# A change to a kernel

A Trainium2 kernel in Tile. Each change is traced through the code before it is run; then its result is given, and at the end why.

## The inputs

From the reference program:

~~~python
D_MODEL = 1024
BATCH = 1
SEQ = 256
DEPTH = 2
CHUNK = 64
N_A = DEPTH // 2
N_B = DEPTH - N_A
N_DENSE = (DEPTH + 1) // 2
N_MOE = DEPTH // 2
GMLP_CHUNK = 128
A_FFN = 6 * D_MODEL
A_HALF = A_FFN // 2
A_GROUPS = 8
A_GROUP_DIM = A_HALF // A_GROUPS
B_HEAD_DIM = 64
B_HEADS = D_MODEL // B_HEAD_DIM
Q_BLOCK = 128
D_FF = ((8 * D_MODEL // 3 + 255) // 256) * 256
N_EXPERTS = 8
TOP_K = 2
D_EXPERT = 7 * D_MODEL // 2
RMS_EPS = 1e-6
NEG_INF = -1e30
DEPTH_2 = 1
MIX_WIDTH = D_MODEL
ATT_HEADS = 8
ATT_HEAD_DIM = 64
ATT_W = ATT_HEADS * ATT_HEAD_DIM
ROPE_DIM = ATT_HEAD_DIM // 4
ROPE_THETA = 500000.0
MOBA_BLOCK = 256
MOBA_TOPK = 3
Q_BLOCK_2 = 64
MLSTM_HEADS = 4
MLSTM_QK_DIM = 64
MLSTM_V_DIM = 128
ML_QK_W = MLSTM_HEADS * MLSTM_QK_DIM
ML_V_W = MLSTM_HEADS * MLSTM_V_DIM
MLSTM_CHUNK = 64
D_FF_2 = 4 * D_MODEL
EPS = 1e-6
IN_SPLITS = (ATT_W, ATT_W, ATT_W, ML_QK_W, ML_QK_W, ML_V_W, ML_V_W, MLSTM_HEADS, MLSTM_HEADS)
_drawn_inputs = setup_inputs
def setup_inputs(seed=0):
    out = dict(first_inputs(seed))
    for name, value in second_inputs(seed + 1).items():
        if name != "x":
            out[name + "_2"] = value
    return out
def setup_inputs(seed=0):
    import zlib
    import numpy as np
    out = dict(_drawn_inputs(seed))
    spreads = {}
    factors = {'kv_norm_g': 8.0,
     'kv_b_f': 2.775,
     'k_norm_g': 2.831,
     'b_norm_g': 3.402,
     'q_norm_g': 8.0,
     'b_igate_2': 64.0,
     'g_mlstm_out_2': 66.917,
     'g_mix_post_2': 54.525,
     'g_mlp_pre_2': 55.826,
     'g_mlp_post_2': 84.64,
     'm_norm_g': 4.067}
    for name, (base, spread) in spreads.items():
        noise = np.random.default_rng([zlib.crc32(name.encode()), seed]).standard_normal(out[name].shape)
        drawn = base * np.exp(spread * noise) if base else spread * noise
        out[name] = __import__('jax').numpy.asarray(drawn.astype(out[name].dtype))
    for name, factor in factors.items():
        out[name] = (out[name] * factor).astype(out[name].dtype)
    return out
~~~

## The kernel

This version passes the check below. Parts that the changes do not touch are left out, as marked.

~~~python
import math
from contextlib import ExitStack
from fractions import Fraction
import numpy as np
import concourse.bass as bass
import concourse.tile as tile
from concourse import mybir
from concourse._compat import with_exitstack
F32 = mybir.dt.float32
F32R = mybir.dt.float32r
I32 = mybir.dt.int32
AF = mybir.ActivationFunctionType
OP = mybir.AluOpType
AX = mybir.AxisListType
D = 1024
KD = D // 128
NT = 2
# ... lines 18 to 23 left out
CAP = 96
# ... lines 25 to 32 left out
):
    nc = tc.nc
    ACT, DVE, PE, POOL = nc.scalar, nc.vector, nc.tensor, nc.gpsimd
    const = ctx.enter_context(tc.tile_pool(name="const", bufs=1))
    small = ctx.enter_context(tc.tile_pool(name="small", bufs=4))
    comm = ctx.enter_context(tc.tile_pool(name="comm", bufs=2))
    wp = ctx.enter_context(tc.tile_pool(name="wp", bufs=3))
# ... lines 40 to 42 left out
    def pi():
        return ps_i.tile([128, 512], F32, name="pi")
    def pt():
        return ps_t.tile([128, 512], F32, name="pt")
    def po():
        return ps_o.tile([128, 512], F32, name="po")
# ... lines 49 to 51 left out
    h = [const.tile([128, D], F32, name=f"h{t}") for t in range(NT)]
    def load_h(t):
        nc.sync.dma_start(h[t], x[0, t * 128:(t + 1) * 128, :])
    g_a = comm.tile([128, D], F32, name="gb")
# ... lines 56 to 61 left out
    first = small.tile([128, 1], F32, name="first", bufs=1)
    ACT.activation(first, ident[:, 0:1], AF.Square)
    POOL.affine_select(ident, ident, pattern=[[1, 128]], compare_op=OP.is_equal, fill=0.0,
                       base=0, channel_multiplier=-1)
    tri = const.tile([128, 128], F32, name="tri")
    POOL.memset(tri, 1.0)
    POOL.affine_select(tri, tri, pattern=[[1, 128]], compare_op=OP.is_ge, fill=0.0,
                       base=0, channel_multiplier=-1)
# ... lines 70 to 73 left out
    POOL.affine_select(maskb, maskb, pattern=[[-1, 128]], compare_op=OP.is_ge,
                       fill=NEG, base=0, channel_multiplier=1)
# ... lines 76 to 85 left out
    def rsqrt(ss, n, inv_d, out=None):
        v = small.tile([128, 32], F32, name="rs_v", bufs=2)[:, :n]
        w = small.tile([128, 32], F32, name="rs_w", bufs=2)[:, :n]
        i = small.tile([128, 32], I32, name="rs_i", bufs=2)[:, :n]
        t = small.tile([128, 32], F32, name="rs_t", bufs=2)[:, :n]
        y = small.tile([128, 32], F32, name="rs_y")[:, :n] if out is None else out
# ... lines 92 to 94 left out
        DVE.tensor_scalar(i, v.bitcast(I32), 1, None, op0=OP.logical_shift_right)
# ... lines 96 to 105 left out
        DVE.scalar_tensor_tensor(y, t, 2.38924456, y, op0=OP.add, op1=OP.mult)
        vyy(v)
        DVE.scalar_tensor_tensor(t, t, -10.0 / 3.0, t, op0=OP.add, op1=OP.mult)
        DVE.scalar_tensor_tensor(y, t, 5.0, y, op0=OP.add, op1=OP.mult)
        return y
    def log_sigmoid(dst, src, shape):
        def tmp(nm):
            return small.tile([128, 32], F32, name=nm, bufs=1)[:, :shape]
        a, e, s, s2, p = tmp("ls_a"), tmp("ls_e"), tmp("ls_s"), tmp("ls_s2"), tmp("ls_p")
        DVE.scalar_tensor_tensor(a, src, -1.0, src, op0=OP.mult, op1=OP.max)
        ACT.activation(e, a, AF.Exp, scale=-1.0)
        DVE.tensor_scalar(s, e, 2.0, None, op0=OP.add)
# ... lines 118 to 125 left out
        DVE.tensor_scalar(a, src, 0.0, None, op0=OP.min)
        DVE.tensor_sub(dst, a, p)
    class Unit:
        def __init__(self, K, N, pieces, kk=None, lazy=False, pool=None, spare=None):
            self.K, self.N, self.pieces, self.pool = K, N, pieces, pool
            self.raws, self.parts, self.done, self.k, self.at, self.ring = [], [], 0, 0, 0, []
            self.kk = 1024 // N if pool is not None or spare is not None else kk or 2048 // N
            while self.k < K and spare != []:
                self.load(spare.pop(0) if spare else None)
            if not lazy:
                self.split()
        def load(self, spare=None):
            N, k0 = self.N, self.k
            k1 = self.k = min(self.K, k0 + self.kk)
            if self.pool is not None:
                raw = comm.tile([128, 1024], F32, name="xn")
            elif spare is not None:
                sp, tag, bufs = spare
                raw = sp.tile([128, 1024], F32, name=tag, bufs=bufs)
            else:
                raw = wp.tile([128, 2048], F32, name="raw", bufs=raw_bufs)
            view = raw[:, :(k1 - k0) * N].rearrange("p (k n) -> p k n", n=N)
            for n0, n1, src in self.pieces:
                queue = nc.sync if self.pool is None else POOL
                queue.dma_start(view[:, :, n0:n1],
                                src[128 * k0:128 * k1, :].rearrange("(k p) n -> p k n", p=128))
            self.raws.append((raw, (k1 - k0) * N))
            self.ring.append(self.pool is None and spare is None)
        def split(self, one=1.0, after=0, sub=DVE):
# ... lines 155 to 160 left out
            for raw, w in self.raws[self.done:]:
                view = raw[:, :w].rearrange("p (k n) -> p k n", n=self.N)
                nk = w // self.N
                for k0 in range(0, nk, ks):
                    k1 = min(nk, k0 + ks)
                    if self.pool is not None:
                        hi = self.pool.tile([128, 1024], F32R, name="yhi", bufs=1)
# ... lines 168 to 171 left out
                    m = (k1 - k0) * self.N
                    hi, lo = (a[:, :m].rearrange("p (k n) -> p k n", n=self.N) for a in (hi, lo))
                    split(hi, lo, view[:, k0:k1], sub, one if len(self.parts) >= after else 1.0)
                    self.parts += [(hi[:, k], lo[:, k]) for k in range(k1 - k0)]
# ... lines 176 to 198 left out
    def proj(ps, xT, unit, K=KD):
        hi, lo = xT
        for k in range(K):
            PE.matmul(ps, hi[:, k, :], unit.hi(k), start=(k == 0), stop=False)
            PE.matmul(ps, hi[:, k, :], unit.lo(k), start=False, stop=False)
            PE.matmul(ps, lo[:, k, :], unit.hi(k), start=False, stop=(k == K - 1))
    def outproj(o, zT, unit, K, first, last, u0=0, mid=None):
        hi, lo = zT
        for ns in ((0,), (1,)) if last else ((0, 1),):
            if ns == (1,) and mid is not None:
                mid()
            for k in range(K):
                st, sp = first and k == 0, last and k == K - 1
                for n in ns:
                    c = slice(n * 512, n * 512 + 512)
                    PE.matmul(o[n], hi[:, k, :], unit.hi(u0 + k)[:, c], start=st, stop=False)
# ... lines 215 to 218 left out
    def transpose_split(hi, lo, src, K):
        for k0 in range(0, K, 4):
            kn = min(4, K - k0)
            p = pt().rearrange("p (k n) -> p k n", k=4)
            for k in range(kn):
                PE.transpose(p[:, k, :], src[:, (k0 + k) * 128:(k0 + k + 1) * 128], ident)
            split(hi[:, k0:k0 + kn, :], lo[:, k0:k0 + kn, :], p[:, :kn, :])
    def transpose_steps(hi, lo, src, K, bank):
        p, n = [], src.shape[0]
        def step(k):
            if k == 0:
                p.append(bank().rearrange("p (k n) -> p k n", k=4))
# ... lines 231 to 234 left out
    def run(steps):
        for f in steps:
            f()
    def gain(src_row, eng=None):
        g = comm.tile([128, D], F32, name="gb")
        bcast_row(g, src_row, eng)
        return g
    def ones_after(x):
        one = small.tile([128, 1], F32, name="one_after", bufs=2)
        DVE.tensor_scalar(one, x, 0.0, 1.0, op0=OP.mult, op1=OP.add)
        return one
    rstd = [None, None]
    def scaled(t, g, o=None, f=None):
        hg = comm.tile([128, D], F32, name="xn")
# ... lines 249 to 256 left out
    def scaled_T(hg):
        hi = comm.tile([128, KD, 128], F32R, name="xThi")
        lo = comm.tile([128, KD, 128], F32R, name="xTlo")
        transpose_split(hi, lo, hg, KD)
        return hi, lo
    def row_rstd(t, scr=None, both=False):
        if t == 0:
            rstd[0] = small.tile([128, NT], F32, name="rstd", bufs=3)
            rstd[1] = small.tile([128, NT], F32, name="rsum", bufs=2)
        scr = comm.tile([128, D], F32, name="xn") if scr is None else scr
        ts = slice(t, t + 1)
        ACT.activation(scr, h[t], AF.Square, accum_out=rstd[1][:, ts])
        if both:
            ts = slice(0, NT)
        if not both or t == NT - 1:
            rsqrt(rstd[1][:, ts], ts.stop - ts.start, 1.0 / D, rstd[0][:, ts])
    def rs(t):
        return rstd[0][:, t:t + 1]
    def prep(t, g, o=None, f=None, both=False):
        xT = scaled_T(scaled(t, g, o, f))
        row_rstd(t, both=both)
# ... lines 278 to 281 left out
    with tc.tile_pool(name="pa", bufs=2) as pa:
        load_h(1)
        units = [Unit(KD, 512, [(0, 512, a_w_in[0][:, A_HALF:A_HALF + 512])], kk=2, lazy=True)]
        xT = [prep(t, g_a, both=True) for t in range(NT)]
# ... lines 286 to 298 left out
        ssv = small.tile([128, 8, 8], F32, name="rk_gt", bufs=1)[:, 0:NT, 0:6]
        for c in range(6):
            un = units[0] if c == 0 else Unit(
                KD, 512, [(0, 512, a_w_in[0][:, A_HALF + 512 * c:A_HALF + 512 * c + 512])], kk=2 if c == 1 else None)
            for t in range(NT):
                p = pi()
# ... lines 305 to 310 left out
            if c == 1:
                g_f = gain(f_norm_g[0])
                p = pt()
# ... lines 314 to 317 left out
        ssum = small.tile([128, NT], F32, name="ssum")
        DVE.reduce_sum(ssum, ssv, axis=AX.X)
        rv = rsqrt(ssum, NT, 1.0 / A_HALF)
        o = [[po(), po()] for _ in range(NT)]
        prev = None
        def a_unit(g):
            return Unit(3, D, [(0, D, a_w_out[0][384 * g:384 * g + 384, :])])
        for g in range(8):
            c = slice(384 * g, 384 * g + 384)
            un = Unit(KD, 384, [(0, 384, a_w_in[0][:, c])], kk=4)
# ... lines 328 to 330 left out
            for t in range(NT):
                p = pi()
# ... lines 333 to 336 left out
            for t in range(NT):
# ... lines 338 to 341 left out
                p = pt()[:, :384]
# ... lines 343 to 365 left out
    def rotary(pool):
# ... lines 367 to 386 left out
        for _ in range(6):
            sc = Fraction(2) ** (11 - math.floor(math.log2(float(left))))
            part = Fraction(math.floor(left * sc)) / sc
            chunks.append(float(part))
            left -= part
        for part in reversed(chunks):
            for a in (alo, ahi.bitcast(F32)):
                DVE.tensor_scalar(pr, a, part, None, op0=OP.mult)
# ... lines 395 to 398 left out
        ACT.activation(sin[:, :, 0, :], acc, AF.Sin, scale=2.0 * math.pi)
        DVE.scalar_tensor_tensor(acc, acc, -1.0, acc, op0=OP.mult, op1=OP.max)
        DVE.tensor_scalar(acc, acc, -1.0, 0.25, op0=OP.mult, op1=OP.add)
        ACT.activation(cos[:, :, 0, :], acc, AF.Sin, scale=2.0 * math.pi)
    with tc.tile_pool(name="pf", bufs=2) as pf:
        g_b = gain(b_norm_g[0])
        o = [[po(), po()] for _ in range(NT)]
        prev = None
        NJ = D_FF // 256
        def f_unit(j):
            return Unit(2, D, [(0, D, f_w_out[0][256 * j:256 * j + 256, :])])
        for j in range(NJ):
            un = Unit(KD, 512, [(0, 256, f_w_in[0][:, 256 * j:256 * j + 256]),
                                (256, 512, f_w_in[0][:, D_FF + 256 * j:D_FF + 256 * j + 256])])
            zs = []
            for t in range(NT):
                p = pi()
# ... lines 416 to 440 left out
    def av_T(dst, p, ncol):
        q = pt()
# ... lines 443 to 457 left out
    def key_rows(pool, name, w, both):
        wa, wb = w[:, 0], w[:, 1]
        p = pt()[:, :256]
        PE.matmul(p, wa[:, 0, :], tri_ones, start=True, stop=False)
        if both:
# ... lines 463 to 469 left out
    def add_row(dst, r, rows, first):
        PE.matmul(dst, pair[:, r:r + 1].to_broadcast([128, 128]), rows, start=first, stop=True)
    def attention(pool, half, qT, kT, vv, o_dst, cum=None, lg_bufs=6):
        sums = [pool.tile([128, 8], F32, name="rs", bufs=4) for _ in range(NT)]
        ps, lgs, pTs, acc = {}, {}, {}, {}
# ... lines 475 to 478 left out
        def products(b, i):
            keys = 128 * (b + 1)
            for s in range(2):
                ps[b, i + s] = po()
            hs = [range(8)[heads(b, i + s)] for s in range(2)]
            for j in range(512 // keys):
                for s in range(2):
                    hh = hs[s][j]
                    pr = slice(64 * s, 64 * s + 64)
                    PE.matmul(ps[b, i + s][:, j * keys:(j + 1) * keys], qT[pr, hh // 2, 128 * b:128 * b + 128],
                              kT[pr, hh // 2, 0:keys], start=True, stop=cum is None)
                for s in range(2):
                    if cum is not None:
                        add_row(ps[b, i + s][:, j * keys:(j + 1) * keys], 8 * half + hs[s][j],
                                cum[0][:, 0:keys], False)
        def scores(b, i):
# ... lines 495 to 498 left out
            p = ps[b, i]
# ... lines 500 to 502 left out
            mx = small.tile([128, 4], F32, name="mx")[:, :nh]
            nm = small.tile([128, 4], F32, name="nm")[:, :nh]
            DVE.reduce_max(mx, p.rearrange("p (j k) -> p j k", j=nh), axis=AX.X)
# ... lines 506 to 518 left out
        def values(b, i):
            pT = pTs[b, i]
            if b not in acc:
                acc[b] = pi()
# ... lines 523 to 532 left out
    def head_T(dst, src, t, scale):
        n = src.shape[-1] // 128
        p = pt().rearrange("p (k n) -> p k n", k=4)[:, :n, :]
# ... lines 536 to 565 left out
    wr = const.tile([128, KD, 8], F32, name="wr")
    POOL.dma_start(wr, m_w_router[0].rearrange("(k p) e -> p k e", p=128))
    before = const.tile([128, 8, 8], F32, name="before")
    POOL.memset(before, 1.0)
    POOL.affine_select(before, before, pattern=[[1, 8], [-1, 8]], compare_op=OP.is_ge, fill=0.0,
                       base=-1, channel_multiplier=0)
    L = const.tile([128, NT, 8], F32, name="L")
    sel = const.tile([128, NT, 8], F32R, name="sel")
    sel1 = const.tile([128, NT, 8], F32, name="sel1")
    mgs = []
    def route(t, xf):
        for k0 in range(0, KD, 4):
            p = pt().rearrange("p (k n) -> p k n", k=4)
            for k in range(4):
                PE.transpose(p[:, k, :], mgs[t][:, (k0 + k) * 128:(k0 + k + 1) * 128], ident)
            if k0 == 0:
                ACT.activation(xf[:, k0:k0 + 4, :], p, AF.Copy)
            else:
                DVE.tensor_copy(xf[:, k0:k0 + 4, :], p)
        p = pt()[:, :8]
        for k in range(KD):
            PE.matmul(p, xf[:, k, :], wr[:, k, :], start=(k == 0), stop=(k == KD - 1))
        Lt = L[:, t, :]
        DVE.tensor_copy(Lt, p)
        gt, eq = (small.tile([128, 8, 8], F32, name=nm, bufs=1) for nm in ("rk_gt", "rk_eq"))
        rank = small.tile([128, 8], F32, name="rank", bufs=1)
        other, own = Lt[:, None, :].to_broadcast([128, 8, 8]), Lt[:, :, None].to_broadcast([128, 8, 8])
        DVE.tensor_tensor(eq, other, own, op=OP.is_equal)
        DVE.tensor_tensor(gt, other, own, op=OP.is_gt)
        DVE.tensor_mul(eq, eq, before)
        DVE.tensor_add(gt, gt, eq)
        DVE.reduce_sum(rank, gt, axis=AX.X)
        DVE.tensor_scalar(sel[:, t, :], rank, 1.5, None, op0=OP.is_le)
        DVE.tensor_scalar(sel1[:, t, :], rank, 0.5, None, op0=OP.is_le)
        return ones_after(rank[:, 0:1])
    ahead_of_moe = ExitStack()
    wx = ahead_of_moe.enter_context(tc.tile_pool(name="wx", bufs=2))
    with tc.tile_pool(name="pb", bufs=2) as pb:
# ... lines 604 to 607 left out
        def project(un, xT, f, N=512, then=None):
            for t in range(NT):
                p = pi()[:, :N]
# ... lines 611 to 614 left out
        gate = [pb.tile([128, D], F32, name=f"gate{t}", bufs=1) for t in range(NT)]
        for c in range(2):
            project(Unit(KD, 512, [(0, 512, b_w_in[0][:, D + 512 * c:D + 512 * c + 512])]), xT,
                    lambda t, p: ACT.activation(gate[t][:, 512 * c:512 * c + 512], p, AF.Sigmoid, scale=rs(t)))
        def head_norm(dst, nh=8, forget=False):
            c0, w = 16 * forget, 64 * nh
            def f(t, p):
# ... lines 622 to 627 left out
                ss = small.tile([128, 8], F32, name="ssh")[:, :nh]
                DVE.reduce_sum(ss, sq.rearrange("p (j k) -> p j k", j=nh), axis=AX.X)
# ... lines 630 to 634 left out
        def q_unit(c):
            return Unit(KD, 512, [(0, 512, b_w_in[0][:, 512 * c:512 * c + 512])])
        def k_unit(h0, h1):
            if h0 == 0:
                return Unit(KD, 16 + 64 * h1, [(0, 16, kv_w[:, 2 * D:2 * D + 16]),
                                               (16, 16 + 64 * h1, kv_w[:, 0:64 * h1])], kk=4)
            return Unit(KD, 64 * (h1 - h0), [(0, 64 * (h1 - h0), kv_w[:, 64 * h0:64 * h1])], kk=4)
        def v_unit(c):
            return Unit(KD, 512, [(0, 512, kv_w[:, D + 512 * c:D + 512 * c + 512])])
# ... lines 644 to 659 left out
            return lambda t: head_T(kT[:, h0 // 2:h1 // 2], ks[c][t], t, cols[:, 8:9])
        un, nxt = nxt, k_unit(4, 10)
        project(un, xT, head_norm(ks[0], 4, True), 272, q_T(0))
        lf = pb.tile([128, NT, 16], F32, name="lf", bufs=1)
        log_sigmoid(lf.rearrange("p a b -> p (a b)"), fx.rearrange("p a b -> p (a b)"), 32)
        cw = row_weights(pb, 5, lf)
        un, nxt = nxt, k_unit(10, 16)
        project(un, xT, head_norm(ks[1], 6), 384, q_T(1))
        un, nxt = nxt, v_unit(0)
        project(un, xT, head_norm(ks[2], 6), 384, k_T(0, 0, 4))
        cq = pb.tile([128, NT, 16], F32, name="cq", bufs=1)
        p = pt()[:, :32].rearrange("p (t n) -> p t n", t=2)
        PE.matmul(p[:, 0, :], tri, lf[:, 0, :], start=True, stop=True)
        PE.matmul(p[:, 1, :], ones, lf[:, 0, :], start=True, stop=False)
        PE.matmul(p[:, 1, :], tri, lf[:, 1, :], start=False, stop=True)
        DVE.tensor_copy(cq, p)
        crows = key_rows(pb, "crows", cw, False)
        vvs = [[], []]
        def val(c):
            def f(t, p):
                vt = pb.tile([128, 512], F32, name="vt", bufs=4)
                ACT.activation(vt, p, AF.Copy, scale=rs(t))
                vvs[c].append(vt)
            return f
        def o_dst(c):
            def f(b, acc, rc):
                tmp = pb.tile([128, 512], F32, name="qk", bufs=4)
                DVE.tensor_mul(tmp.rearrange("p (j k) -> p j k", j=8), acc, rc)
                gs = gate[b][:, 512 * c:512 * c + 512]
                DVE.tensor_mul(gs, gs, tmp)
            return f
        cum = (crows, cq)
        att = [attention(pb, c, qT[c], kT[:, 4 * c:4 * c + 4], vvs[c], o_dst(c), cum, 5) for c in range(2)]
        un, nxt = nxt, v_unit(1)
        project(un, xT, val(0), then=k_T(1, 4, 10))
        for a in att[0]:
            a[0]()
        project(nxt, xT, val(1), then=k_T(2, 10, 16))
        for a0, a1 in zip(att[0], att[1]):
            a0[1]()
            a1[0]()
            a0[2]()
        def wo_unit(c):
            return Unit(4, D, [(0, D, b_w_out[0][512 * c:512 * c + 512, :])])
        o = [[po(), po()] for _ in range(NT)]
        def end_b(t):
            hg = scaled(t, g_m, o[t])
            mgs.append(hg)
        out_project([gate[t][:, 0:512] for t in range(NT)], wo_unit(0),
                    [gate[t][:, 512:1024] for t in range(NT)], wo_unit(1), o, att[1], end_b,
                    lambda: route(0, comm.tile([128, KD, 128], F32, name="gb")))
    if stop == "B":
        return finish()
    with tc.tile_pool(name="pm", bufs=2) as pm:
        iota = pm.tile([128, 4 * CAP], F32, name="iota", bufs=1)[:, :3 * CAP]
        POOL.iota(iota, pattern=[[1, 3 * CAP]], base=0, channel_multiplier=0, allow_small_or_imprecise_dtypes=True)
        stri = pm.tile([128, 128], F32R, name="stri", bufs=1)
        DVE.tensor_sub(stri, tri, ident)
        def t28(nm):
            return pm.tile([128, NT, 8], F32, name=nm, bufs=1)
        def t2(nm):
# ... lines 721 to 747 stand in the diff
            DVE.reduce_max(m1, L, axis=AX.X)
            DVE.tensor_sub(sel2, sel.bitcast(F32), sel1)
            DVE.tensor_mul(x2, sel2, L)
            DVE.reduce_sum(m2, x2, axis=AX.X)
            e2, w1, w2 = t2("e2"), t2("w1"), t2("w2")
            DVE.tensor_sub(e2, m2, m1)
            DVE.tensor_mul(e2, e2, rstd[0])
            ACT.activation(e2, e2, AF.Exp)
            DVE.tensor_scalar(w1, e2, 1.0, None, op0=OP.add)
            DVE.reciprocal(w1, w1)
            DVE.tensor_mul(w2, w1, e2)
            gates = t28("gates")
            DVE.tensor_mul(sel1, sel1, b28(w1))
            DVE.tensor_mul(sel2, sel2, b28(w2))
            DVE.tensor_add(gates, sel1, sel2)
            return cnti, gates
        def col(a, t, e):
# ... lines 765 to 771 stand in the diff
            for i in range(ne):
                xgh = pm.tile([128, KD, 128], F32R, name="xgh", bufs=3)
                xgl = pm.tile([128, KD, 128], F32R, name="xgl", bufs=3)
                for a in (xgh, xgl):
# ... lines 776 to 803 stand in the diff
            for t in range(NT):
                PE.transpose(q[:CAP, 128 * t:128 * t + 128], oh[:, t, :].bitcast(F32), ident)
            ohT = pm.tile([128, 256], F32R, name="ohT", bufs=2)[:CAP]
            if gate is None:
                DVE.tensor_copy(ohT, q[:CAP, :256])
                return ohT
            for t in range(NT):
                PE.matmul(q[:CAP, 256:257], oh[:, t, :].bitcast(F32), gate(t), start=(t == 0), stop=(t == NT - 1))
            gg = small.tile([128, 4], F32, name="nm")[:CAP, 0:1]
            DVE.tensor_copy(ohT, q[:CAP, :256])
            DVE.tensor_copy(gg, q[:CAP, 256:257])
            return ohT, gg
        def w_in_of(e):
            if isinstance(e, int):
                return m_w_in[0, e]
            return m_w_in[0].rearrange("e d n -> (e d) n")[bass.ds(e * D, D), :]
        def w_out_of(e, c):
            if isinstance(e, int):
                return m_w_out[0, e, 512 * c:512 * c + 512, :]
            return m_w_out[0].rearrange("e d n -> (e d) n")[bass.ds(e * D_EXP + 512 * c, 512), :]
        def unit_in(e, c, s, **kw):
            c0 = D_EXP * s + 512 * c
            return Unit(KD, 512, [(0, 512, w_in_of(e)[:, c0:c0 + 512])], **kw)
        def unit_out(e, c, **kw):
            return Unit(4, D, [(0, D, w_out_of(e, c))], **kw)
        zTs = []
        for i in range(2):
            zTs.append([pm.tile([128, 4, 128], F32R, name=f"{nm}{i}", bufs=1) for nm in ("zh", "zl")])
            for a in zTs[i]:
                POOL.memset(a[:, :, CAP:].bitcast(F32), 0.0)
        def y_tiles():
            yh = pm.tile([128, D], F32R, name="yhi", bufs=1)
            yl = pm.tile([128, D], F32R, name="ylo", bufs=1)
            return yh[:CAP], yl[:CAP]
        def more_of(e, gates, base):
            res, steps = gather([e], base)
            run(steps)
            xgT, oh, rg = res[0]
            ohT = back(oh)
            oo = [po(), po()]
            for c in range(7):
                ps = []
                for s in range(2):
                    un = unit_in(e, c, s, pool=pm)
                    ps.append(pi())
                    proj(ps[s], xgT, un)
                    ps[s] = ps[s][:CAP]
                z = pm.tile([128, 512], F32, name="z")[:CAP]
                ACT.activation(z, ps[0], AF.Silu, scale=rg)
                DVE.scalar_tensor_tensor(z, ps[1], rg, z, op0=OP.mult, op1=OP.mult)
                zh, zl = zTs[c % 2]
                run(transpose_steps(zh[:, :, :CAP], zl[:, :, :CAP], z, 4, pt))
                outproj(oo, (zh, zl), unit_out(e, c, pool=pm), 4, c == 0, c == 6)
            yh, yl = y_tiles()
            for n in range(2):
                cs = slice(512 * n, 512 * n + 512)
                split(yh[:, cs], yl[:, cs], oo[n][:CAP])
            for n in range(2):
                for t in range(NT):
                    cs = slice(512 * n, 512 * n + 512)
                    p = pt()
                    PE.matmul(p, ohT[:, 128 * t:128 * t + 128], yh[:, cs], start=True, stop=False)
                    PE.matmul(p, ohT[:, 128 * t:128 * t + 128], yl[:, cs], start=False, stop=True)
                    DVE.scalar_tensor_tensor(h[t][:, cs], p, col(gates, t, e), h[t][:, cs],
                                             op0=OP.mult, op1=OP.add)
        W = w_in_2[0]
        hu = {}
        def ahead():
            hu[0] = Unit(KD, 256, [(0, 256, W[:, 2560:2816])], lazy=True, spare=[])
            hu[1] = Unit(KD, 264, [(0, 264, W[:, 2816:3080])], lazy=True, spare=[])
            hu[2] = Unit(KD, 512, [(0, 512, W[:, 1536:2048])], lazy=True, spare=[])
# ... lines 875 to 881 stand in the diff
            for i, ch in enumerate(chunks):
                order += [("a", i), ("b", i)] + ([("o", i - 1)] if i else [])
            order.append(("o", len(chunks) - 1))
            units, loads = [], []
            for kind, i in order:
                key = chunks[i] + ({"a": (0,), "b": (1,), "o": ()}[kind])
                if key in early:
                    un = early[key]
                else:
                    un = (unit_out if kind == "o" else unit_in)(*key, lazy=True, spare=[])
                un.kk = 2048 // un.N
                loads += [un] * -(-(un.K - un.k) // un.kk)
                units.append(un)
            in_ring = [sum(sum(un.ring) for un in units)]
            loads += ahead()
            pairs = [un for un in units for _ in range(4)]
            at = [0]
            def load_more():
                while loads and in_ring[0] < raw_bufs:
                    loads.pop(0).load()
                    in_ring[0] += 1
            def split_next():
                if at[0] < len(pairs):
                    un = pairs[at[0]]
                    if un.split_piece(held if 2 <= at[0] < 8 else 1.0):
                        in_ring[0] -= 1
                        load_more()
                    at[0] += 1
            load_more()
            for _ in range(split_bufs):
                split_next()
            state, gt, acc = {}, {}, []
            steps, res = [], []
            def in_pair(p, xgT, un, q):
                hi, lo = xgT
                for k in (2 * q, 2 * q + 1):
                    PE.matmul(p, hi[:, k, :], un.hi(k), start=(k == 0), stop=False)
                    PE.matmul(p, hi[:, k, :], un.lo(k), start=False, stop=False)
                    PE.matmul(p, lo[:, k, :], un.hi(k), start=False, stop=(k == KD - 1))
            def out_mms(oo, zT, un, k, c, ns):
                hi, lo = zT
                mms = []
                for n in ns:
                    cs = slice(n * 512, n * 512 + 512)
                    mms.append((oo[n], hi[:, k, :], un.hi(k)[:, cs], c == 0 and k == 0, False))
                    mms.append((oo[n], hi[:, k, :], un.lo(k)[:, cs], False, False))
                for n in ns:
                    cs = slice(n * 512, n * 512 + 512)
                    mms.append((oo[n], lo[:, k, :], un.hi(k)[:, cs], False, c == 6 and k == 3))
                return mms
            def y_split(e, n):
                yh, yl = state["y"]
                gg = state["back", e][1]
                cs = slice(512 * n, 512 * n + 512)
                ACT.activation(yh[:, cs], state["oo"][n][:CAP], AF.Copy, scale=gg)
                DVE.scalar_tensor_tensor(yl[:, cs], state["oo"][n][:CAP], gg, yh[:, cs].bitcast(F32),
                                         op0=OP.mult, op1=OP.subtract)
            def y_back(e, n):
                yh, yl = state["y"]
                ohT = state["back", e][0]
                cs = slice(512 * n, 512 * n + 512)
                for t in range(NT):
                    for y in (yh, yl):
                        PE.matmul(acc[NT * n + t], ohT[:, 128 * t:128 * t + 128], y[:, cs],
                                  start=(e == 0 and y is yh), stop=(e == 7 and y is yl))
            for (kind, i), un in zip(order, units):
                e, c = chunks[i]
                if kind != "o":
                    xgT, oh, rg = got[e]
                    bank = pi()
                    p = bank[:CAP]
                    for q in range(4):
                        in_pair(bank, xgT, un, q)
                        if kind == "a" and q == 3:
                            z = state["z"] = pm.tile([128, 512], F32, name="z")[:CAP]
                            ACT.activation(z, p, AF.Silu, scale=rg)
                        if kind == "b" and q == 3:
                            z = state["z"]
                            DVE.scalar_tensor_tensor(z, p, rg, z, op0=OP.mult, op1=OP.mult)
                        if i == 1 and kind == "a" and q == 1:
                            run(tr)
                            gt["cnti"], gt["gates"] = weights()
                        split_next()
                    if kind == "a" and c == 1 and e > 0:
                        for n in range(2):
                            if not acc:
                                acc += [po() for _ in range(4)]
                            y_back(e - 1, n)
                    if kind == "b":
                        zh, zl = state["zT", i] = zTs[i % 2]
                        tr = transpose_steps(zh[:, :, :CAP], zl[:, :, :CAP], z, 4, pi)
                    continue
                nxt = chunks[i + 1] if i + 1 < len(chunks) else None
                final = nxt is None
                if c == 0:
                    state["oo"] = [pt(), pt()]
                oo, zT = state["oo"], state.pop(("zT", i))
                if nxt is not None:
                    n_e, n_c = nxt
                    where = {}
# ... lines 982 to 992 stand in the diff
                    where[11] = lambda tr=tr: run(tr)
                    m = 0
                    for k in range(4):
                        for o_, st_, mv, a, z_ in out_mms(oo, zT, un, k, c, (0, 1)):
                            PE.matmul(o_, st_, mv, start=a, stop=z_)
                            m += 1
# ... lines 999 to 1005 stand in the diff
                        for n in range(2):
                            y_split(e, n)
                else:
                    state["y"] = y_tiles()
                    for n in range(2):
                        for k in range(4):
                            for o_, st_, mv, a, z_ in out_mms(oo, zT, un, k, c, (n,)):
                                PE.matmul(o_, st_, mv, start=a, stop=z_)
                            if n == k:
                                hu[0].split_piece()
                        if n == 1:
                            over = nc.values_load(gt["cnti"][0:1, 0:1], min_val=0, max_val=256)
                        y_split(e, n)
                    for n in range(2):
                        y_back(e, n)
                        for t in range(NT):
# ... lines 1022 to 1038 stand in the diff
                    more_of(e, gates, base)
        xT = [prep(t, g_pre) for t in range(NT)]
    ahead_of_moe.close()
    if stop == "M":
        return finish()
    def post(t, o, g, pool, tag, bufs):
        tmp, ss = [], small.tile([128, 2], F32, name="ss2")
        for n in range(2):
            scr = pool.tile([128, 512], F32, name=tag, bufs=bufs)
            ACT.activation(scr, o[n], AF.Square, accum_out=ss[:, n:n + 1])
            tmp.append(pool.tile([128, 512], F32, name=tag, bufs=bufs))
            DVE.tensor_mul(tmp[n], o[n], g[:, 512 * n:512 * n + 512])
        s1 = small.tile([128, 1], F32, name="ss")
        DVE.tensor_add(s1, ss[:, 0:1], ss[:, 1:2])
        r = rsqrt(s1, 1, 1.0 / D)
        def add(n):
            c = slice(n * 512, n * 512 + 512)
            DVE.scalar_tensor_tensor(h[t][:, c], tmp[n], r, h[t][:, c], op0=OP.mult, op1=OP.add)
        return add
    with tc.tile_pool(name="ph", bufs=2) as ph:
        def one(shape, nm, dt=F32):
            return ph.tile(shape, dt, name=nm, bufs=1)
        gml = one([128, 512], "gml")
        bcast_row(gml, g_mlstm_out_2[0:1, :])
        bif = one([128, 8], "bif")
        bcast_row(bif[:, 0:4], b_igate_2[0:1, :])
        bcast_row(bif[:, 4:8], b_fgate_2[0:1, :])
        mqT, mkT = one([128, 2, 256], "mqT"), one([128, 2, 256], "mkT")
        qT, kT = one([128, 4, 256], "qT"), one([128, 4, 256], "kT")
        g_up = gain(g_mlp_pre_2[0:1, :])
        def sec_of(c0, c1, f, un=None):
            un = un.split() if un else Unit(KD, c1 - c0, [(0, c1 - c0, W[:, c0:c1])])
            for t in range(NT):
                p = pi()[:, :c1 - c0]
                proj(p, xT[t], un)
                f(t, p)
        def keep(dst, name):
            def f(t, p):
                s = ph.tile([128, 512], F32, name=name)
                ACT.activation(s, p, AF.Copy, scale=rs(t))
                dst.append(s)
            return f
        mo = [one([128, 512], f"mo{t}") for t in range(NT)]
        gif = one([128, NT, 8], "gif")
        def o_gate(t, p):
            w = 256 if p.shape[-1] == 264 else 0
            ACT.activation(mo[t][:, w:w + 256], p[:, :256], AF.Sigmoid, scale=rs(t))
            if w:
                DVE.scalar_tensor_tensor(gif[:, t, :], p[:, 256:], rs(t), bif, op0=OP.mult, op1=OP.add)
                DVE.tensor_mul(mo[t], mo[t], gml)
        sec_of(2560, 2816, o_gate, hu[0])
        sec_of(2816, 3080, o_gate, hu[1])
        ms = []
        sec_of(1536, 2048, keep(ms, "sb"), hu[2])
        lfm = one([128, NT, 4], "lfm")
        fpre = one([128, NT, 4], "fpre")
        DVE.tensor_copy(fpre, gif[:, :, 4:8])
        log_sigmoid(lfm.rearrange("p a b -> p (a b)"), fpre.rearrange("p a b -> p (a b)"), 8)
        gw = row_weights(ph, 6, lfm, gif[:, :, 0:4])
        mv = []
        sec_of(2048, 2560, keep(mv, "mv"))
        for t in range(NT):
            q = pt().rearrange("p (k n) -> p k n", k=4)
            for k in range(4):
                PE.transpose(q[:, k, :], ms[t][:, 128 * k:128 * k + 128], ident)
            ts = slice(128 * t, 128 * t + 128)
            ACT.activation(mqT[:, :, ts], q[:, 0:2, :], AF.Copy)
            DVE.tensor_copy(mkT[:, :, ts], q[:, 2:4, :])
        Bt = one([128, NT, 4], "Bt")
        p = pt()[:, :8].rearrange("p (t n) -> p t n", t=2)
# ... lines 1109 to 1136 left out
        def m_scores(b, hs):
            keys = 128 * (b + 1)
            nh = 512 // keys
            pg = po()
            pq = {hh % 2: po() for hh in range(4)[hs]}
# ... lines 1142 to 1145 left out
            for c, hh in zip(cols, range(4)[hs]):
# ... lines 1147 to 1150 left out
            for c, hh in zip(cols, range(4)[hs]):
# ... lines 1152 to 1154 left out
            DVE.reduce_max(mx, pg.rearrange("p (j k) -> p j k", j=nh), axis=AX.X)
            DVE.tensor_scalar(mx, mx, 0.0, None, op0=OP.max)
            nmx = small.tile([128, 4], F32, name="mx")[:, :nh]
# ... lines 1158 to 1171 left out
        mixed = [one([128, D], f"mixed{t}") for t in range(NT)]
# ... lines 1173 to 1176 left out
        DVE.tensor_tensor(rden, rden, enm, op=OP.max)
        DVE.reciprocal(rden, rden)
        accm = {}
        def m_values(b, hs):
            sT = ph.tile([128, 512], F32, name="pT")
            av_T(sT, Es[b, hs.start], 512)
            if b not in accm:
                accm[b] = pi()
# ... lines 1185 to 1189 left out
            if hs.start == b:
                ss = small.tile([128, 4], F32, name="ssh")
# ... lines 1192 to 1197 left out
                f = small.tile([128, 4], F32, name="hf")
# ... lines 1199 to 1210 left out
        o = [[po(), po()] for _ in range(NT)]
        def wo2(c):
            return Unit(4, D, [(0, D, w_out_2[0][512 * c:512 * c + 512, :])])
        hgs = []
        def end_h(t):
            hgs.append(scaled(t, g_up, f=post(t, o[t], g_post, ph, "lg", 6)))
            row_rstd(t, mixed[t], True)
# ... lines 1218 to 1221 left out
        held = ones_after(xT[1][1][:, KD - 1, 127:128].bitcast(F32))
    if stop == "H":
        return finish()
    with tc.tile_pool(name="pu", bufs=2) as pu:
        g_post = gain(g_mlp_post_2[0:1, :])
        o = [[po(), po()] for _ in range(NT)]
        prev = None
        def u_unit(j):
            return Unit(4, D, [(0, D, w_down_2[0][512 * j:512 * j + 512, :])])
        for j in range(8):
            un = Unit(KD, 512, [(0, 512, w_up_2[0][:, 512 * j:512 * j + 512])], lazy=True)
            un.split(held if j == 1 else 1.0)
            zs = []
            for t in range(NT):
                p = pi()
# ... lines 1237 to 1264 left out
def kernel(**inputs):
# ... lines 1266 to 1274 left out
    out = nc.dram_tensor("out_0_dram", (1, 256, D), F32, kind="ExternalOutput").ap()
# ... lines 1276 to 1279 left out
~~~

## The check

Each version is built for the chip and then run in the instruction-level simulator with its race detector on. The run must end, and the outputs must be finite and agree with the reference within bounds. A version can fail by a data race, a semaphore race, a deadlock, NaN or inf, wrong values, a read of memory that it has not written, or a refusal by the build. The simulator fills memory that was never written with NaN and refuses most reads of bytes that still belong to an earlier tile. Tile gives a tile its slot at its first write; tiles of one tag take their slots in the order in which the code first writes them, while other ready work may be reordered; a deadlock over slots is found when the kernel is built.

## Change 1, to the kernel above

~~~diff
--- before.py
+++ after.py
@@ -721,27 +721,34 @@
             return pm.tile([128, NT], F32, name=nm, bufs=1)
         def b28(a):
             return a[:, :, None].to_broadcast([128, NT, 8])
-        held = route(1, pm.tile([128, KD, 128], F32, name="yhi", bufs=1))
         pos = small.tile([128, 8, 8], F32, name="rk_eq", bufs=1)[:, 0:NT, :]
-        p = pt()[:, :24].rearrange("p (t n) -> p t n", t=3)
         ones_r = tri1[:, 128:256]
-        PE.matmul(p[:, 0, :], stri, sel[:, 0, :], start=True, stop=True)
-        PE.matmul(p[:, 1, :], ones_r, sel[:, 0, :], start=True, stop=False)
-        PE.matmul(p[:, 1, :], stri, sel[:, 1, :], start=False, stop=True)
-        PE.matmul(p[:, 2, :], ones_r, sel[:, 0, :], start=True, stop=False)
-        PE.matmul(p[:, 2, :], ones_r, sel[:, 1, :], start=False, stop=True)
-        DVE.tensor_copy(pos, p[:, 0:2, :])
         xn = []
-        for t in range(NT):
+        def tile_0():
+            p = pt()[:, :8]
+            PE.matmul(p, stri, sel[:, 0, :], start=True, stop=True)
+            DVE.tensor_copy(pos[:, 0, :], p)
+            rows_of(0)
+        def rows_of(t):
             nh_ = comm.tile([128, D], F32R, name="xThi")
             nl_ = comm.tile([128, D], F32R, name="xTlo")
             split(nh_, nl_, mgs[t])
             xn.append((nh_, nl_))
-        for t in range(NT):
-            row_rstd(t, pm.tile([128, D], F32, name="yhi", bufs=1), both=True)
+        def tile_1():
+            p = pt()[:, :16].rearrange("p (t n) -> p t n", t=2)
+            PE.matmul(p[:, 0, :], ones_r, sel[:, 0, :], start=True, stop=False)
+            PE.matmul(p[:, 0, :], stri, sel[:, 1, :], start=False, stop=True)
+            DVE.tensor_copy(pos[:, 1, :], p[:, 0, :])
+            PE.matmul(p[:, 1, :], ones_r, sel[:, 0, :], start=True, stop=False)
+            PE.matmul(p[:, 1, :], ones_r, sel[:, 1, :], start=False, stop=True)
+            DVE.tensor_copy(counts, p[:, 1, :])
+            rows_of(1)
+            for t in range(NT):
+                row_rstd(t, pm.tile([128, D], F32, name="yhi", bufs=1), both=True)
+        counts = pm.tile([128, 8], F32, name="counts", bufs=1)
         def weights():
             cnt = pm.tile([128, 1], F32, name="cnt", bufs=1)
-            DVE.reduce_max(cnt, p[:, 2, :], axis=AX.X)
+            DVE.reduce_max(cnt, counts, axis=AX.X)
             cnti = pm.tile([128, 1], I32, name="cnti", bufs=1)
             DVE.tensor_copy(cnti, cnt)
             m1, m2, sel2, x2 = t2("m1"), t2("m2"), t28("sel2"), t28("x2")
@@ -765,7 +772,7 @@
             if isinstance(e, int):
                 return a[:, t, e:e + 1]
             return a[:, t, bass.ds(e, 1)]
-        def gather(es, base, bank=pt):
+        def gather(es, base, bank=pt, halves=False):
             ne = len(es)
             oh = pm.tile([128, NT, 2, CAP], F32R, name="oh")
             xg = []
@@ -776,28 +783,45 @@
                     POOL.memset(a[:, :, CAP:].bitcast(F32), 0.0)
                 xg.append((xgh, xgl))
             rg = small.tile([128, 4], F32, name="mx")
-            def hot():
-                for t in range(NT):
+            def hot(ts=range(NT)):
+                for t in ts:
                     for i, e in enumerate(es):
                         DVE.tensor_scalar(oh[:, t, i, :], iota[:, base:base + CAP], col(pos, t, e),
                                           col(sel.bitcast(F32), t, e), op0=OP.is_equal, op1=OP.mult)
-            def group(k0):
-                p = bank()[:, :4 * CAP].rearrange("p (k i n) -> p k i n", k=2, i=2)
+            ps = {}
+            def part(k0, t):
+                if t == 0:
+                    ps[k0] = bank()[:, :4 * CAP].rearrange("p (k i n) -> p k i n", k=2, i=2)
                 for k in range(2):
                     c = slice(128 * (k0 + k), 128 * (k0 + k) + 128)
-                    for t in range(NT):
-                        for s in range(2):
-                            PE.matmul(p[:, k, :ne, :], xn[t][s][:, c], oh[:, t, :ne, :],
-                                      start=(t == 0 and s == 0), stop=(t == 1 and s == 1))
+                    for s in range(2):
+                        PE.matmul(ps[k0][:, k, :ne, :], xn[t][s][:, c], oh[:, t, :ne, :],
+                                  start=(t == 0 and s == 0 and k == 0), stop=(t == 1 and s == 1),
+                                  skip_group_check=True)
+            def group(k0, ts=range(NT)):
+                for t in ts:
+                    part(k0, t)
+                p = ps[k0]
                 for i in range(ne):
                     split(xg[i][0][:, k0:k0 + 2, :CAP], xg[i][1][:, k0:k0 + 2, :CAP], p[:, :, i, :])
-            def factors():
+            def factors(bank=bank):
                 q = bank()
                 for i in range(ne):
                     for t in range(NT):
                         PE.matmul(q[:CAP, i:i + 1], oh[:, t, i, :].bitcast(F32), rs(t), start=(t == 0), stop=(t == NT - 1))
                 DVE.tensor_copy(rg[:CAP, :ne], q[:CAP, :ne])
             res = [(xg[i], oh[:, :, i, :], rg[:CAP, i:i + 1]) for i in range(ne)]
+            if halves:
+                def head():
+                    hot((0,))
+                    for k0 in range(0, KD, 2):
+                        part(k0, 0)
+                def tail():
+                    hot((1,))
+                    for k0 in range(0, KD, 2):
+                        group(k0, (1,))
+                    factors(pt)
+                return res, [head, tail]
             return res, [hot] + [(lambda k0=k0: group(k0)) for k0 in range(0, KD, 2)] + [factors]
         def back(oh, bank=pt, gate=None):
             q = bank()
@@ -875,7 +899,7 @@
             for u, kk in zip(range(3), (8, 4, 4)):
                 hu[u].kk = kk
             return [hu[u] for u in range(3) for _ in range(8 // hu[u].kk)]
-        def experts(early, first):
+        def experts(early, first, held):
             got = dict(enumerate(first))
             chunks = [(e, c) for e in range(8) for c in range(7)]
             order = []
@@ -982,11 +1006,11 @@
                     if n_c == 1:
                         gate = lambda t, e=n_e: gt["gates"][:, t, e:e + 1]
                         where[5] = lambda e=n_e: state.__setitem__(("back", e), back(got[e][1], pi, gate))
-                    if n_e % 2 == 1 and n_e < 7 and n_c in (2, 3):
+                    if n_e % 2 == 0 and n_c in (2, 3):
                         if n_c == 2:
-                            r, st = gather([n_e + 1, n_e + 2], 0, pi)
-                            steps = st
-                            got[n_e + 1], got[n_e + 2] = r
+                            es = [q for q in (n_e + 1, n_e + 2) if q < 8]
+                            r, steps = gather(es, 0, pi)
+                            got.update(zip(es, r))
                             where[3] = steps[0]
                         else:
                             where[5] = steps[5]
@@ -999,7 +1023,7 @@
                             if m in where:
                                 where[m]()
                         split_next()
-                    if n_e % 2 == 1 and n_e < 7 and n_c >= 3:
+                    if n_e % 2 == 0 and n_c >= 3:
                         steps[n_c - 2]()
                     if c == 6:
                         state["y"] = y_tiles()
@@ -1022,17 +1046,21 @@
                             cs = slice(512 * n, 512 * n + 512)
                             DVE.tensor_add(h[t][:, cs], acc[NT * n + t], h[t][:, cs])
             return over, gt["gates"]
+        tile_0()
+        first, steps = gather([0], 0, po, True)
+        steps[0]()
+        held = route(1, pm.tile([128, KD, 128], F32, name="yhi", bufs=1))
+        tile_1()
         early = {(0, c, s): unit_in(0, c, s, lazy=True) for c, s in ((0, 0), (0, 1), (1, 0))}
         xg, y = [(pm, "xgh", 3), (pm, "xgl", 3)], [(pm, "ylo", 1), (pm, "yhi", 1)]
         gbs, xns, wxs = [(comm, "gb", 2)] * 2, [(comm, "xn", 2)] * 2, [(wx, "st", 2)] * 2
-        for e, c, spare in ((0, 4, xg + y), (1, 4, wxs + gbs), (2, 3, xns + [(pm, "st", 1)])):
-            early[e, c, 0] = unit_in(e, c, 0, lazy=True, spare=spare)
+        for e, c, s, spare in ((0, 2, 1, xg + y), (1, 4, 0, wxs + gbs), (2, 3, 0, xns + [(pm, "st", 1)])):
+            early[e, c, s] = unit_in(e, c, s, lazy=True, spare=spare)
         g_pre = gain(g_mix_pre_2[0:1, :])
         g_post = gain(g_mix_post_2[0:1, :])
-        first, steps = gather([0, 1], 0)
-        run(steps)
+        steps[1]()
         with tc.manual_schedule(engines={mybir.EngineType.PE, mybir.EngineType.Activation, mybir.EngineType.DVE}):
-            over, gates = experts(early, first)
+            over, gates = experts(early, first, held)
         with tc.If(over > CAP, preferred_fallthrough_block=False):
             for base in (CAP, 2 * CAP):
                 with tc.For_i(0, 8, 1) as e:
~~~

### Trace

1. Hunks in order.
   - Setup: `held = route(1, ...)` leaves the top. `pos` (pool `small`, tag `rk_eq`, bufs=1) stays where it was, now ahead of route(1). The joint PSUM tile `p` of 3x8 columns becomes one `pt` tile of 8 columns in `tile_0` and one of 2x8 in `tile_1`. `row_rstd` moves into `tile_1`. A new SBUF tile `counts` of 128x8 is added and `weights` reads it.
   - `gather`: `halves`, `hot(ts)`, `part`, `group(k0, ts)`, `factors(bank)`; a single start flag per bank.
   - `experts` takes `held`; the gather grouping becomes [1,2], [3,4], [5,6], [7].
   - Tail: `tile_0()`, gather of expert 0 in four `po` banks, `steps[0]()`, `route(1, ...)`, `tile_1()`, the early units, `steps[1]()`. The first spare unit becomes (0, 2, 1).

2. Accumulation flags in `part`. Does k=1 add onto stale data without its own start? Bank k0=0: t=0, k=0, s=0 has start. All 128 partitions are written, so bits for the full bank in all four quadrants clear, and that matmul sets columns 0..95 (ne=1). Its s=1 adds. k=1, s=0 goes to columns 192..287, where the bits are clear, so it overwrites; s=1 adds. In the tail, t=1 has no start and adds to both. With ne=2 the columns are 0..191 and 192..383, the same way. The Trainium skill's PSUM page describes this idiom: `first_mm` only on the first matmul of the bank, disjoint columns afterwards. `start=(t == 0 and s == 0 and k == 0)` closes it.

3. Flags in `tile_1`. Group p[:,0] starts, adds, and is copied out; then p[:,1] starts in the same bank and clears the bits. Column group 0 is already complete and only bits are cleared, not data, so `pos[:, 1, :]` keeps its values either way. `counts` is written by `DVE.tensor_copy(counts, p[:, 1, :])` before `weights` reads it; `counts` is SBUF F32. No fault here.

4. `po` banks. The head holds four banks until the tail splits them. The `o` of the previous stage is two pairs, four `po` tiles. They are last read by `end_b`, whose products `mgs` come before. Does anything between head and tail ask for `po`? Route(1) uses `pt`, `tile_1` uses `pt`, and `factors(pt)` uses `pt`. `acc` takes four `po` only inside `experts`, after the splits. The pool sizes are left out, but four were already live at once in `o = [[po(), po()] for _ in range(NT)]`, so four slots exist.

5. `rstd`. `factors` reads `rs(t)`; it runs in the tail after `tile_1` has called `row_rstd` for both t. The head does not call it. Ordered as needed.

6. Single-slot SBUF tags around route(1). Tag `yhi` in `pm`: first route(1)'s `xf`, then two `row_rstd` scratch tiles, then the spare load; each one's readers end before the next needs the slot. That rotates cleanly.

7. Tag `rk_eq` in `small`. Two makers are printed:
   - `gt, eq = (small.tile([128, 8, 8], F32, name=nm, bufs=1) for nm in ("rk_gt", "rk_eq"))` inside `route`;
   - `pos = small.tile([128, 8, 8], F32, name="rk_eq", bufs=1)[:, 0:NT, :]`.
   
   Same pool, same name, one slot. Before the change route(1) ran first, so the sequence of first writes was eq(0), eq(1), pos. What is it now?

8. First writes by hand, following code order.
   - route(0), in the previous stage: eq(0) takes the slot; its last reader is `DVE.tensor_add(gt, gt, eq)`; freed.
   - `tile_0()`: `DVE.tensor_copy(pos[:, 0, :], p)` is the first write of pos; pos takes the slot.
   - `steps[0]()`: `hot((0,))` reads `col(pos, 0, 0)`.
   - `route(1, ...)`: `DVE.tensor_tensor(eq, other, own, op=OP.is_equal)` is the first write of eq(1), which needs the slot.

9. Can pos be free by then? A release depends on all of a tile's accessors. Pos is still to be written by `DVE.tensor_copy(pos[:, 1, :], p[:, 0, :])` in `tile_1`, read by `hot((1,))`, by every later gather inside `experts`, and by `more_of`. So eq(1) waits for the release of pos.

10. Can pos's remaining accessors run without eq(1)? `tile_1` uses `PE.matmul(p[:, 0, :], stri, sel[:, 1, :], ...)`. `sel[:, 1, :]` is written only in route(1), from `rank`, from `gt`, to which `eq` is added. The copy to `pos[:, 1, :]` needs that matmul. The cycle is: eq(1) -> release of pos -> write of pos[:,1] -> sel[:,1] -> rank -> eq(1).

11. Could a reordering break it by writing eq(1) before pos? Tiles of one tag are first written in code order, and `tile_0()` stands before `route(1, ...)`. Nor is the tag `rk_gt` an escape: it is a separate slot and does not hold pos. The cycle holds on every schedule.

12. Remaining places. The regrouped gather gives, at n_e=0, experts 1 and 2; at n_e=6, only 7. Steps 0 and 5 run at n_c=2 and 3, steps 1..4 at n_c=3..6, so all six run. `xgh` has three slots: at n_e=2 the live one is expert 2 plus the new 3 and 4, three in all. At n_e=0 the spare (0, 2, 1) piece in `xgh` must be split before expert 2's tile takes its slot; the split order lies partly behind left-out lines, so it stays open and is not needed for the verdict.

13. Weighing: the arithmetic of the split gather looks sound. The one-slot tag `rk_eq` is held by long-lived `pos` across a `route(1)` that needs the same slot and on which pos itself depends. That is certain and is met while the kernel is scheduled, before any value exists. The forecast is a deadlock over slots, found at build.

Verdict before the run: it deadlocks (chance of passing: 4 in 100).

### Result

The version deadlocked.

~~~text
DeadlockException: Deadlock detected!
Tile xgh_5879 (needed by I-5881, InstMemset from kernel.py::783) is waiting for a slot of tag 'xgh' (without tag= or offset=, a tile's tag is its name) of pool 'pm' (bufs=3); all of that tag's slots are held by xgh_5316, xgh_5422, xgh_5875.
Tile xgl_5880 (needed by I-5882, InstMemset from kernel.py::783) is waiting for a slot of tag 'xgl' (without tag= or offset=, a tile's tag is its name) of pool 'pm' (bufs=3); all of that tag's slots are held by xgl_5317, xgl_5424, xgl_5876.
Tile gb_5444 (needed by I-5445, InstDMACopy from kernel.py::51) is waiting for a slot of tag 'gb' (without tag= or offset=, a tile's tag is its name) of pool 'comm' (bufs=2); all of that tag's slots are held by gb_5434, gb_5436.
Tile rk_eq_5366 (needed by I-5368, InstTensorTensor from kernel.py::593) is waiting for a slot of tag 'rk_eq' (without tag= or offset=, a tile's tag is its name) of pool 'small' (bufs=1); all of that tag's slots are held by rk_eq_5298.
Tile raw_5499 (needed by I-5500, InstDMACopy from kernel.py::150) is waiting for a slot of tag 'raw' (without tag= or offset=, a tile's tag is its name) of pool 'wp' (bufs=7); all of that tag's slots are held by raw_5412, raw_5414, raw_5416, raw_5418, raw_5420, raw_5479, raw_5489.
If the tiles on a line above must be live at the same time, raise bufs= for their tag or give some of them another tag.
  line 1304, in kernel: with tile.TileContext(nc) as tc:
~~~

## Trying a fix

Steps 7 to 11 found it: rk_eq_5366, the `eq` of route(1), waits in I-5368 for the one `rk_eq` slot, held by rk_eq_5298, `pos`. The waits on xgh, xgl, gb and raw follow from that. `pos` needs a slot that `route` never claims; `ls_a` is idle here.

~~~diff
--- before.py
+++ after.py
@@ -722,5 +722,5 @@
         def b28(a):
             return a[:, :, None].to_broadcast([128, NT, 8])
-        pos = small.tile([128, 8, 8], F32, name="rk_eq", bufs=1)[:, 0:NT, :]
+        pos = small.tile([128, NT, 8], F32, name="ls_a", bufs=1)
         ones_r = tri1[:, 128:256]
         xn = []
~~~

The printed users of `ls_a` are `log_sigmoid` in stage B, finished before `pos`, and in stage H, after its last reader. With 64 bytes in a slot of 128, no space is added. Expert 2's `xgh` comes after unit (0, 2, 1) is consumed, so the three slots should rotate. What remains is a hidden user of `ls_a`, or a fault in the split accumulation that the deadlock hid; both look unlikely. Chance of passing: 83 in 100.

The patched version passed the check.

The run confirms that `pos` in slot `ls_a` ends the deadlock, and that the waits on the other four tags went with it; the patched version was not run on a chip. The patch cures the fault and gives up no part of the change. That `ls_a` is idle rests on its printed users. A tag of its own would break the cycle too, but it takes space of its own and was not tried.

## Why change 1 failed

The rule is the one stated in the check: a tile gets its slot at its first write, in code order within a tag. A one-slot tag therefore cannot hold a tile whose remaining accesses depend on a later tile of that tag. In the earlier kernel `route(1, ...)` ran before `pos` was written, and that order protected these lines.

On a chip. The build stops while the instructions are being ordered, so no program exists and nothing reaches a chip.

The trace in hindsight. Steps 7 to 11 decided it, and they hold.

Step 4's slot count and step 12's spare order rested on left-out lines. The patched version keeps the `po`, `xgh` and flag code of steps 2 to 4 and 12 and passed, which settles those doubts for the check.

To carry over. When a producer call is moved behind the first write of a long-lived tile, list the tags the call writes inside: a tag shared with that tile deadlocks if no slot of it is left for the call and the release of every held slot depends on the tile that the call writes in that tag.
